# A change to a kernel

A Trainium2 kernel in Tile for eight cores. Each change is traced through the code before it is run; then its result is given, and at the end why.

## The inputs

From the reference program:

~~~python
D_MODEL = 1024
BATCH = 1
SEQ = 256
DEPTH = 2
D_PLE = 256
D_POOL = 512
D_CONV = D_MODEL - D_POOL
POOL_WINDOWS = (2, 4, 8, 16)
N_POOL_GROUPS = len(POOL_WINDOWS)
POOL_GROUP_DIM = D_POOL // N_POOL_GROUPS
CONV_WIDTH = 31
D_IN_PROJ = D_POOL + 2 * D_CONV
D_FF_DENSE = 2816
N_EXPERTS = 8
TOP_K = 2
D_FF_EXPERT = 3584
N_DENSE = (DEPTH + 1) // 2
N_MOE = DEPTH // 2
DEEPNORM_ALPHA = (2.0 * DEPTH) ** 0.25
DEEPNORM_BETA = (8.0 * DEPTH) ** -0.25
LN_EPS = 1e-5
kernel_name = "hybrid_pool_conformer_moe_deepnorm"
_drawn_inputs = setup_float32
def setup_float32(seed: int = 0) -> dict:
    key = jax.random.key(0)
    ks = iter(jax.random.split(key, 32))
    f32 = jnp.float32
    def nrm(shape, scale):
        return jax.random.normal(next(ks), shape, f32) * scale
    def gain(shape):
        return 1.0 + nrm(shape, 0.02)
    L = DEPTH
    return {
        "x": nrm((BATCH, SEQ, D_MODEL), 1.0),
        "p": nrm((DEPTH, BATCH, SEQ, D_PLE), 1.0),
        "w_in": nrm((L, D_MODEL, D_IN_PROJ), D_MODEL ** -0.5),
        "pool_w": nrm((L, N_POOL_GROUPS, POOL_GROUP_DIM, POOL_GROUP_DIM), POOL_GROUP_DIM ** -0.5),
        "pool_scale": gain((L, D_POOL)),
        "conv_w": nrm((L, CONV_WIDTH, D_CONV), CONV_WIDTH ** -0.5),
        "conv_b": nrm((L, D_CONV), 0.02),
        "conv_ln_g": gain((L, D_CONV)),
        "conv_ln_b": nrm((L, D_CONV), 0.02),
        "conv_pw": nrm((L, D_CONV, D_CONV), D_CONV ** -0.5),
        "w_out": nrm((L, D_MODEL, D_MODEL), DEEPNORM_BETA * D_MODEL ** -0.5),
        "ln1_g": gain((L, D_MODEL)),
        "ln1_b": nrm((L, D_MODEL), 0.02),
        "dense_w1": nrm((N_DENSE, D_MODEL, D_FF_DENSE), D_MODEL ** -0.5),
        "dense_w3": nrm((N_DENSE, D_MODEL, D_FF_DENSE), D_MODEL ** -0.5),
        "dense_w2": nrm((N_DENSE, D_FF_DENSE, D_MODEL), DEEPNORM_BETA * D_FF_DENSE ** -0.5),
        "router_w": nrm((N_MOE, D_MODEL, N_EXPERTS), D_MODEL ** -0.5),
        "exp_w1": nrm((N_MOE, N_EXPERTS, D_MODEL, D_FF_EXPERT), D_MODEL ** -0.5),
        "exp_w3": nrm((N_MOE, N_EXPERTS, D_MODEL, D_FF_EXPERT), D_MODEL ** -0.5),
        "exp_w2": nrm((N_MOE, N_EXPERTS, D_FF_EXPERT, D_MODEL), DEEPNORM_BETA * D_FF_EXPERT ** -0.5),
        "ln2_g": gain((L, D_MODEL)),
        "ln2_b": nrm((L, D_MODEL), 0.02),
        "ple_gate_w": nrm((L, D_MODEL, D_MODEL), D_MODEL ** -0.5),
        "ple_w": nrm((L, D_PLE, D_MODEL), DEEPNORM_BETA * D_PLE ** -0.5),
    }
def setup_float32(seed=0):
    import zlib
    import numpy as np
    out = dict(_drawn_inputs(seed))
    spreads = {}
    factors = {'pool_scale': 7.327, 'conv_b': 5.899, 'conv_ln_g': 7.109, 'conv_ln_b': 8.0}
    for name, (base, spread) in spreads.items():
        noise = np.random.default_rng([zlib.crc32(name.encode()), seed]).standard_normal(out[name].shape)
        drawn = base * np.exp(spread * noise) if base else spread * noise
        out[name] = __import__('jax').numpy.asarray(drawn.astype(out[name].dtype))
    for name, factor in factors.items():
        out[name] = (out[name] * factor).astype(out[name].dtype)
    return out
def setup_inputs():
    return {k: jnp.asarray(v).astype(jnp.bfloat16) for k, v in setup_float32(0).items()}
~~~

## The kernel

This version passes the check below. Lines that stand in the diff are not repeated here, as marked.

~~~python
import numpy as np
import ml_dtypes
from concourse import mybir
import concourse.bass as bass
ACT = mybir.ActivationFunctionType
OP = mybir.AluOpType
BF = mybir.dt.bfloat16
F32 = mybir.dt.float32
F32R = mybir.dt.float32r
AX = mybir.AxisListType
ALPHA = 4.0 ** 0.25
EPS = 1e-5
G = [list(range(8))]
def input_shard_spec():
    c = ("core_a", "core_b", "hbm")
    return {
        "pool_w": (None, ("core_a", "core_b"), None, "hbm"),
        "pool_scale": (None, c),
        "conv_w": (None, None, c),
        "conv_b": (None, c),
        "dense_w1": (None, None, c),
        "dense_w3": (None, None, c),
        "dense_w2": (None, c, None),
        "exp_w1": (None, c, None, None),
        "exp_w3": (None, c, None, None),
        "exp_w2": (None, c, None, None),
    }
def _consts():
    bf = ml_dtypes.bfloat16
    ident = np.eye(128, dtype=np.float32)
    band = np.zeros((4, 128, 2, 256), np.float32)
    for g, w in enumerate((2, 4, 8, 16)):
        m = np.zeros((256, 256), np.float32)
        for t in range(256):
            lo = max(0, t - w + 1)
            m[lo : t + 1, t] = 1.0 / min(t + 1, w)
            m[t, t] -= 1.0
        band[g] = m.reshape(2, 128, 256).transpose(1, 0, 2)
    tri = np.triu(np.ones((128, 128), np.float32), 1)
    iota = np.broadcast_to(np.arange(256, dtype=np.float32), (128, 256))
    misc = np.concatenate([ident, tri, iota], axis=1).astype(bf)
    return misc, band.astype(bf)
def kernel(tc, ins, outs):
    nc = tc.nc
    misc_np, band_np = _consts()
    misc_d = nc.inline_tensor(misc_np, name="c_misc")
    band_d = nc.inline_tensor(band_np, name="c_band")
# ... lines 48 to 53 stand in the diff
        d = nc.sync.dma_start(out=out, in_=in_)
        chain.append(d)
        return d
    def wload(out, in_):
# ... lines 58 to 63 stand in the diff
    with ExitStack() as es:
        cp = es.enter_context(tc.sbuf_pool(name="const", bufs=1))
        wp = es.enter_context(tc.sbuf_pool(name="wts", bufs=1))
        ap = es.enter_context(tc.sbuf_pool(name="act", bufs=1))
        a2 = es.enter_context(tc.sbuf_pool(name="act2", bufs=2))
        xp = es.enter_context(tc.sbuf_pool(name="xch", bufs=4))
# ... lines 70 to 79 stand in the diff
        tri = misc[:, 128:256]
        iota = misc[:, 256:512]
        win, winp = [None] * 2, [None] * 2
        def load_win(i, f):
            w = wp.tile([128, 8, 128], BF, name="win_vg", tag="win_vg")
            src = ins["w_in"][i].rearrange("(k p) c -> p k c", p=128)
            f(w[:, :, 0:64], src[:, :, bass.ds(pid * 64 + 512, 64)])
            f(w[:, :, 64:128], src[:, :, bass.ds(pid * 64 + 1024, 64)])
            wpl = wp.tile([128, 8, 128], BF, name="win_p", tag="win_p")
# ... lines 89 to 116 stand in the diff
            wload(t[:], ins["pool_w"][i, 0])
            plw[i] = t
            t = wp.tile([128, 8, 1024], BF, name="WM", tag="WM")
            wload(t[64:128, :, 0:512], ins["conv_pw"][i].rearrange("(r p) c -> p r c", p=64))
            srcw = ins["w_out"][i, 0:512].rearrange("(r p) c -> p r c", p=64)
            for h in range(2):
                wload(t[0:64, 4 * h : 4 * h + 4], srcw[:, 4 * h : 4 * h + 4])
            WM[i] = t
            t = wp.tile([128, 4, 1024], BF, name="WC", tag="WC")
            srcw = ins["w_out"][i, 512:1024].rearrange("(k p) c -> p k c", p=128)
            for h in range(2):
                wload(t[:, 2 * h : 2 * h + 2], srcw[:, 2 * h : 2 * h + 2])
            WC[i] = t
        load_mix(0)
        DN = wp.tile([128, 8704], BF, name="DN", tag="DN")
        dw1 = DN[:, 0:2816].rearrange("p (k c) -> p k c", k=8)
        dw3 = DN[:, 2816:5632].rearrange("p (k c) -> p k c", k=8)
        dw2 = DN[:, 5632:8704].rearrange("p (k c) -> p k c", k=3)
        wload(dw1, ins["dense_w1"][0].rearrange("(k p) c -> p k c", p=128))
        wload(dw3, ins["dense_w3"][0].rearrange("(k p) c -> p k c", p=128))
        wload(dw2[:, 0:2, :], ins["dense_w2"][0, 0:256].rearrange("(k p) c -> p k c", p=128))
        wload(dw2[0:96, 2, :], ins["dense_w2"][0, 256:352])
        def load_ple(i, tg, tp):
            g = wp.tile([128, 8, 1024], BF, name="gw", tag=tg)
            gsrc = ins["ple_gate_w"][i].rearrange("(k p) c -> p k c", p=128)
            for q in range(4):
                wload(g[:, 2 * q : 2 * q + 2], gsrc[:, 2 * q : 2 * q + 2])
            w = wp.tile([128, 2, 1024], BF, name="pw", tag=tp)
            wload(w[:], ins["ple_w"][i].rearrange("(k p) c -> p k c", p=128))
            return g, w
        ones512 = cp.tile([128, 128], BF, name="ones512")
        nc.vector.memset(ones512[:], 1.0 / 512)
        ones1024 = cp.tile([128, 128], BF, name="ones1024")
        nc.vector.memset(ones1024[:], 1.0 / 1024)
# ... lines 151 to 206 stand in the diff
                inc = cc.remote_dma_broadcast_einops(out, in_, remote_sem=recv, **kw)
                cc.wait_inc(recv, inc, acquire=[out])
        def coll_tok(out, in_):
            with tc.collective(replica_groups=G, shared_outs=[out], sems=1) as cc:
                (recv,) = cc.sems
                inc = 0
                for b in range(2):
                    inc += cc.remote_dma_broadcast_einops(
                        out[:, b], in_[16 * b : 16 * b + 16], remote_sem=recv, repeat="R j f -> S (R j) f"
                    )
                cc.wait_inc(recv, inc, acquire=[out])
        def own_tokens(X, dst):
            v = X[:].rearrange("p k (b r j) -> p k b r j", b=2, r=8)
            dv = dst[:].rearrange("p k (b j) -> p k b j", b=2)
            for b in range(2):
                nc.vector.tensor_copy(dv[:, :, b, :], v[:, :, b, bass.ds(pidv, 1), :].rearrange("p k o j -> p k (o j)"))
        def ln_tail(sl, z, T, g, b, out, tag):
# ... lines 224 to 248 stand in the diff
            nc.gpsimd.memset(V2[:, 0:30], 0.0)
            nc.gpsimd.memset(V2[64:128, 284:288], 0.0)
# ... lines 251 to 282 stand in the diff
            for r in range(8):
                nc.tensor.matmul(T[:, 1, :], ones512[64:128], sq[64:128, r, :], start=False, stop=(r == 7), skip_group_check=True)
            pm = pp.tile([128, 8, 32], F32, name="pm", tag="mm")
            for m in range(8):
                for r in range(8):
                    nc.tensor.matmul(
                        pm[:, m, :], WM[i][0:64, r, m * 128 : (m + 1) * 128], YA[0:64, r, :],
                        start=(m == 0 and r == 0), stop=False, skip_group_check=True,
                    )
            sn = ap.tile([128, 8, 32], F32, name="sn", tag="sn")
# ... lines 293 to 298 stand in the diff
                    nc.tensor.matmul(
                        pc[:, m, :], WM[i][64:128, r, m * 128 : (m + 1) * 128], s[64:128, r, :],
                        start=(m == 0 and r == 0), stop=(m == 3 and r == 7), skip_group_check=True,
                    )
            yv = ap.tile([128, 4, 32], BF, name="yv", tag="yv")
            nc.vector.tensor_copy(yv[:], pc[:])
            for m in range(8):
                for k in range(4):
                    nc.tensor.matmul(
                        pm[:, m, :], WC[i][:, k, m * 128 : (m + 1) * 128], yv[:, k, :],
                        start=False, stop=(m == 7 and k == 3), skip_group_check=True,
                    )
            return resid_ln(xo[:], pm[:], 0, i)
        def resid_ln(xf, pm, jn, i):
            z = ap.tile([128, 8, 32], F32, name="z", tag="z")
            nc.vector.scalar_tensor_tensor(z[:], xf, ALPHA, pm, OP.mult, OP.add)
            sq = ap.tile([128, 8, 32], BF, name="sq", tag="sq")
            nc.scalar.activation(sq[:], z[:], ACT.Square)
            zb = ap.tile([128, 8, 32], BF, name="zb", tag="zb")
            nc.vector.tensor_copy(zb[:], z[:])
            T = pp.tile([128, 2, 32], F32, name="T", tag="mm")
            for r in range(8):
                nc.tensor.matmul(T[:, 0, :], ones1024[:], zb[:, r, :], start=(r == 0), stop=False, skip_group_check=True)
            for r in range(8):
                nc.tensor.matmul(T[:, 1, :], ones1024[:], sq[:, r, :], start=False, stop=(r == 7), skip_group_check=True)
            xo = a2.tile([128, 8, 32], F32, name="xn", tag="xn")
            c0 = jn * 32 + i * 8
            ln_tail(slice(0, 128), z[:], T[:], VA[:, c0 : c0 + 8], VA[:, c0 + 16 : c0 + 24], xo[:], "r")
            xb = a2.tile([128, 8, 32], BF, name="xb", tag="xb")
            nc.scalar.copy(xb[:], xo[:])
# ... lines 329 to 334 stand in the diff
                nc.tensor.matmul(ps[:], ident, rc[:, r, :], start=(r == 0), stop=(r == 7))
# ... lines 336 to 342 stand in the diff
        coll(X1[:].rearrange("p r k t -> p r (k t)"), x1b[:].rearrange("p k t -> p (k t)"), repeat="R p f -> S p R f")
        h = ap.tile([128, 3, 256], BF, name="h", tag="hd")
        for m in range(3):
            mm = 128 if m < 2 else 96
            h13 = pp.tile([128, 2, 256], F32, name="h13", tag="mm")
            for j, w in enumerate((dw1, dw3)):
                for k in range(8):
                    nc.tensor.matmul(
                        h13[0:mm, j, :].rearrange("p (r t) -> p r t", r=8), w[:, k, m * 128 : m * 128 + mm], X1[:, :, k, :],
                        start=(k == 0), stop=(k == 7),
                    )
            sl = a2.tile([128, 256], F32, name="sl", tag="sl")
            nc.scalar.activation(sl[0:mm], h13[0:mm, 0, :], ACT.Silu)
            nc.vector.tensor_mul(h[0:mm, m, :], sl[0:mm], h13[0:mm, 1, :])
        def evac_pf(pf, pa, c2):
            o = pf[:].rearrange("p s (m t) -> p m s t", m=8)[:, 2 * c2 : 2 * c2 + 2]
            src = pa[:].rearrange("p j (s t) -> p j s t", s=8)
            if c2 % 2 == 0:
                nc.vector.tensor_copy(o, src)
            else:
                nc.scalar.copy(o, src)
        pf = xp.tile([128, 8, 256], BF, name="pf", tag="X")
        for c2 in range(4):
            pa = pp.tile([128, 2, 256], F32, name="pa", tag="mm")
            for j in range(2):
                c = c2 * 2 + j
                for m in range(3):
                    mm = 128 if m < 2 else 96
                    nc.tensor.matmul(pa[:, j, :], dw2[0:mm, m, c * 128 : (c + 1) * 128], h[0:mm, m, :], start=(m == 0), stop=(m == 2))
            evac_pf(pf, pa, c2)
        ew = []
        NB = 8
        def load_exp(c):
            a = ep.tile([128, 8, 256], BF, name="ew1", tag="ew1")
            b = ep.tile([128, 8, 256], BF, name="ew3", tag="ew3")
            e2 = ep.tile([128, 2, 1024], BF, name="ew2", tag="ew2")
            for t, n in ((a, "exp_w1"), (b, "exp_w3")):
                wload(t[:], ins[n][0, 0, :, c * 256 : (c + 1) * 256].rearrange("(k p) f -> p k f", p=128))
            wload(e2[:], ins["exp_w2"][0, 0, c * 256 : (c + 1) * 256, :].rearrange("(k p) f -> p k f", p=128))
            ew.append((a, b, e2))
        for c in range(4):
            load_exp(c)
        def ple(i, x2, x2b, gw, pw, out):
            pTo = ap.tile([128, 2, 32], BF, name="pTo", tag="pTo")
            own_tokens(pT[i], pTo)
            pq = pp.tile([128, 8, 32], F32, name="pq1", tag="mm")
            for m in range(8):
                for k in range(2):
                    nc.tensor.matmul(
                        pq[:, m, :], pw[:, k, m * 128 : (m + 1) * 128], pTo[:, k, :],
                        start=(m == 0 and k == 0), stop=(m == 7 and k == 1), skip_group_check=True,
                    )
            pg = pp.tile([128, 8, 32], F32, name="pg1", tag="mm")
            for m in range(8):
                for k in range(8):
                    nc.tensor.matmul(
                        pg[:, m, :], gw[:, k, m * 128 : (m + 1) * 128], x2b[:, k, :],
                        start=(m == 0 and k == 0), stop=(m == 7 and k == 7), skip_group_check=True,
                    )
            tg = ap.tile([128, 8, 32], F32, name="tg1", tag="tg")
            nc.scalar.activation(tg[:], pg[:], ACT.Tanh, scale=0.5)
            t2 = ap.tile([128, 8, 32], F32, name="t21", tag="t2")
            nc.vector.scalar_tensor_tensor(t2[:], tg[:], 1.0, pq[:], OP.add, OP.mult)
            nc.vector.tensor_add(out, x2[:], t2[:])
            return t2
        ps = reduce_scatter(pf)
        x2, x2b = resid_ln(x1[:], ps, 1, 0)
        x3b = ap.tile([128, 8, 32], BF, name="x3b", tag="x3b")
        t2 = ple(0, x2, x2b, gw0, pw0, x3b[:])
        x3 = ap.tile([128, 8, 32], F32, name="x3", tag="xo")
        nc.vector.tensor_add(x3[:], x2[:], t2[:])
        X3 = xp.tile([128, 8, 8, 32], BF, name="X3", tag="X")
        coll(X3[:].rearrange("p r k t -> p r (k t)"), x3b[:].rearrange("p k t -> p (k t)"), repeat="R p f -> S p R f")
        load_mix(1)
        for c in range(4, 6):
            load_exp(c)
# ... lines 419 to 430 stand in the diff
        pty = pp.tile([32, 8, 128], BF, name="pty", tag="mm")
# ... lines 432 to 441 stand in the diff
        i8 = ap.tile([32, 8], mybir.dt.uint32, name="i8", tag="i8")
        nc.vector.max(m8[:], L[:])
        nc.vector.max_index(i8[:], m8[:], L[:])
        i8f = ap.tile([32, 8], F32, name="i8f", tag="i8f")
        nc.vector.tensor_copy(i8f[:], i8[:])
        dm = ap.tile([32, 1], F32, name="dm", tag="dm")
        nc.vector.tensor_sub(dm[:], m8[:, 0:1], m8[:, 1:2])
        th = ap.tile([32, 1], F32, name="th", tag="th")
        nc.scalar.activation(th[:], dm[:], ACT.Tanh, scale=0.5)
        w12 = ap.tile([32, 2], F32, name="w12", tag="w12")
        nc.vector.tensor_scalar(w12[:, 0:1], th[:], 0.5, 0.5, OP.mult, OP.add)
        nc.vector.tensor_scalar(w12[:, 1:2], th[:], -0.5, 0.5, OP.mult, OP.add)
        ga = ap.tile([32, 8], F32, name="ga", tag="ga")
        gb = ap.tile([32, 8], F32, name="gb", tag="gb")
        nc.vector.tensor_scalar(ga[:], iota[0:32, 0:8], i8f[:, 0:1], w12[:, 0:1], OP.is_equal, OP.mult)
# ... lines 457 to 463 stand in the diff
        nc.vector.tensor_scalar(mk[:], gate[:], 0.0, None, OP.is_gt)
        mkb = ap.tile([128, 2], BF, name="mkb", tag="mkb")
        nc.vector.tensor_copy(mkb[:], mk[:])
        pr = pp.tile([128, 4], F32, name="pr", tag="mm")
        nc.tensor.matmul(pr[:, 2:3], onesb[:], mkb[:, 0:1], start=True, stop=False, skip_group_check=True)
        nc.tensor.matmul(pr[:, 2:3], onesb[:], mkb[:, 1:2], start=False, stop=False, skip_group_check=True)
# ... lines 470 to 513 stand in the diff
            h13 = hps[f % 3]
# ... lines 515 to 523 stand in the diff
        def down(f, hh):
            e2 = ew[f // 2][2]
            ff = f % 2
            for q in range(2):
                nc.tensor.matmul(
                    po[:, 0, q * 512 : (q + 1) * 512], hh[:, 0:128], e2[:, ff, q * 512 : (q + 1) * 512],
                    start=(f == 0), stop=(f == NF - 1), skip_group_check=True,
# ... lines 531 to 537 stand in the diff
        for f in range(NF):
            hh = up(f)
            if prev is not None:
                down(f - 1, prev)
                if f % 2 == 0 and (f - 1) // 2 + NB < 14:
                    load_exp((f - 1) // 2 + NB)
            prev = hh
        down(NF - 1, prev)
        ptS = pp.tile([128, 2, 256], BF, name="ptS", tag="mm")
        for jb in range(2):
            for b in range(2):
                nc.tensor.transpose(ptS[:, jb, b * 128 : (b + 1) * 128], Pg[:, b, jb * 128 : (jb + 1) * 128], ident)
        Sm = ap.tile([128, 2, 256], BF, name="Sm", tag="Sm")
        for jb in range(2):
            nc.scalar.copy(
                Sm[:, jb].rearrange("p (s b j) -> p b s j", s=8, b=2), ptS[:, jb].rearrange("p (b s j) -> p b s j", s=8, b=2)
            )
        O = xp.tile([128, 2, 1024], BF, name="O", tag="X")
        for jb in range(2):
            nc.vector.tensor_copy(O[:, jb, 0:512], po[:, jb, 0:512])
            nc.scalar.copy(O[:, jb, 512:1024], po[:, jb, 512:1024])
        pf = xp.tile([128, 8, 256], BF, name="pf2", tag="X")
        for c2 in range(4):
            pa = pp.tile([128, 2, 256], F32, name="pa2", tag="mm")
            for j in range(2):
                c = c2 * 2 + j
                for jb in range(2):
                    nc.tensor.matmul(pa[:, j, :], O[:, jb, c * 128 : (c + 1) * 128], Sm[:, jb, :], start=(jb == 0), stop=(jb == 1))
            evac_pf(pf, pa, c2)
        ps = reduce_scatter(pf)
        y2, y2b = resid_ln(y1[:], ps, 1, 1)
        y3b = ap.tile([128, 8, 32], BF, name="y3b", tag="x3b")
        ple(1, y2, y2b, gw1, pw1, y3b[:])
        pt = pp.tile([32, 8, 128], BF, name="ptf", tag="mm")
        for k in range(8):
            nc.tensor.transpose(pt[:, k, :], y3b[:, k, :], ident)
        ot = ap.tile([32, 8, 128], BF, name="ot", tag="yt")
        nc.scalar.copy(ot[:, 0:4], pt[:, 0:4])
        nc.vector.tensor_copy(ot[:, 4:8], pt[:, 4:8])
        OUT = xp.tile([128, 2, 1024], BF, name="OUT", tag="X")
        coll_tok(OUT[:], ot[:].rearrange("p k c -> p (k c)"))
        ov = outs[0][0].rearrange("(b p) c -> p b c", p=128)
        nc.sync.dma_start(out=ov[:, 0, :], in_=OUT[:, 0])
        nc.scalar.dma_start(out=ov[:, 1, :], in_=OUT[:, 1])
~~~

## The check

Each version is built for the chip and then run in the instruction-level simulator with its race detector on. The run must end, and the outputs must be finite and agree with the reference within bounds. A version can fail by a data race, a semaphore race, a deadlock, NaN or inf, wrong values, a read of memory that it has not written, or a refusal by the build. The simulator fills memory that was never written with NaN and refuses most reads of bytes that still belong to an earlier tile. Tile gives a tile its slot at its first write; tiles of one tag take their slots in the order in which the code first writes them, while other ready work may be reordered; a deadlock over slots is found when the kernel is built. The race detector takes semaphore waits and drains, with what follows from them, as order. Queue order serves between TensorE's matmuls and transposes, except in the row-tile case below; on another engine it does not order a compute instruction's write after an earlier compute instruction's read, whatever the distance. It also counts as data races, when nothing orders them, two engines on one PSUM bank and 32-partition quadrant, reads included; two matmuls from different row tiles of one tiling mode into one bank and quadrant; and two Pool instructions in which different Q7 cores both read or both write the same 16 partitions, the cores being counted from each operand's start partition. A wait on an engine's compute instruction covers its earlier compute instructions. Most reads of SBUF or PSUM bytes last written under another tensor's name are refused, padding included.

## Change 1, to the kernel above

~~~diff
--- before.py
+++ after.py
@@ -48,6 +48,7 @@
     pid = nc.sync.partition_id()
     pidv = nc.vector.partition_id()
     chain = []
+    gates = []
     DEPTH = 3
     SY = mybir.DependencyInfo(mybir.DependencyClass.Sync, mybir.DependencyReason.DATA)
     def load(out, in_):
@@ -58,6 +59,8 @@
         d = nc.sync.dma_start(out=out, in_=in_)
         if len(chain) >= DEPTH:
             tc.add_manual_dep(d.ins, chain[-DEPTH].ins.name, SY, reason="pace")
+        while gates:
+            tc.add_manual_dep(d.ins, gates.pop().ins.name, SY, reason="gate")
         chain.append(d)
         return d
     from contextlib import ExitStack
@@ -70,10 +73,11 @@
         ep = es.enter_context(tc.sbuf_pool(name="exp", bufs=8))
         pp = es.enter_context(tc.psum_pool(name="ps", bufs=4))
         acc_p = es.enter_context(tc.psum_pool(name="psacc", bufs=1))
+        nc.scalar.preload_act_table(ACT.Silu)
         x_nat = xp.tile([128, 2, 1024], BF, name="x_nat", tag="X")
         xv = ins["x"][0].rearrange("(b p) c -> p b c", p=128)
         misc = cp.tile([128, 512], BF, name="misc")
-        load(misc[:], misc_d[:, :])
+        nc.scalar.dma_start(out=misc[:], in_=misc_d[:, :])
         for b in range(2):
             load(x_nat[:, b, :], xv[:, b, :])
         ident = misc[:, 0:128]
@@ -89,28 +93,23 @@
             f(wpl[:], src[:, :, bass.ds((pid // 2) * 128, 128)])
             win[i], winp[i] = w, wpl
         load_win(0, load)
-        cw = cp.tile([16, 2, 128], BF, name="cw")
-        nc.vector.memset(cw[:], 0.0)
-        for i in range(2):
-            fl = ins["conv_w"][i].flatten()
-            nc.scalar.dma_start(out=cw[0:15, i, :], in_=fl[0 : 15 * 128].rearrange("(k f) -> k f", k=15))
-            nc.scalar.dma_start(out=cw[15:16, i, 0:64], in_=fl[15 * 128 : 31 * 64].unsqueeze(0))
+        cw = cp.tile([31, 2, 64], BF, name="cw")
+        nc.scalar.dma_start(out=cw[:], in_=ins["conv_w"].rearrange("i k c -> k i c"))
+        band = cp.tile([128, 2, 256], BF, name="band")
+        load(band[:], band_d[bass.ds(pid // 2, 1), :, :, :].rearrange("o p b t -> p (o b) t"))
         vecB = cp.tile([36, 128], BF, name="vecB")
-        nc.vector.memset(vecB[:], 0.0)
-        nc.scalar.dma_start(out=vecB[32:34, 0:64], in_=ins["conv_b"][:, :])
-        nc.scalar.dma_start(out=vecB[34:36, 0:64], in_=ins["pool_scale"][:, :])
+        nc.gpsimd.memset(vecB[:], 0.0)
+        nc.gpsimd.dma_start(out=vecB[32:34, 0:64], in_=ins["conv_b"][:, :])
+        nc.gpsimd.dma_start(out=vecB[34:36, 0:64], in_=ins["pool_scale"][:, :])
         for j, n in enumerate(("conv_ln_g", "conv_ln_b")):
-            nc.scalar.dma_start(out=vecB[16 * j : 16 * j + 16, 64:128], in_=ins[n].rearrange("i (r c) -> (i r) c", c=64))
+            nc.gpsimd.dma_start(out=vecB[16 * j : 16 * j + 16, 64:128], in_=ins[n].rearrange("i (r c) -> (i r) c", c=64))
         vecA = cp.tile([64, 128], BF, name="vecA")
         for j, n in enumerate(("ln1_g", "ln1_b", "ln2_g", "ln2_b")):
-            nc.scalar.dma_start(out=vecA[16 * j : 16 * j + 16, :], in_=ins[n].rearrange("i (k c) -> (i k) c", c=128))
+            nc.gpsimd.dma_start(out=vecA[16 * j : 16 * j + 16, :], in_=ins[n].rearrange("i (k c) -> (i k) c", c=128))
         p_nat = cp.tile([128, 2, 2, 256], BF, name="p_nat")
-        for i in range(2):
-            nc.scalar.dma_start(out=p_nat[:, i], in_=ins["p"][i, 0].rearrange("(b t) c -> t b c", t=128))
+        nc.gpsimd.dma_start(out=p_nat[:], in_=ins["p"][:, 0].rearrange("i (b t) c -> t i b c", t=128))
         rw8 = cp.tile([8, 128, 8], BF, name="rw8")
-        nc.scalar.dma_start(out=rw8[:], in_=ins["router_w"][0].rearrange("(k p) e -> k p e", p=128))
-        band = cp.tile([128, 2, 256], BF, name="band")
-        load(band[:], band_d[bass.ds(pid // 2, 1), :, :, :].rearrange("o p b t -> p (o b) t"))
+        nc.gpsimd.dma_start(out=rw8[:], in_=ins["router_w"][0].rearrange("(k p) e -> k p e", p=128))
         plw, WM, WC = [None] * 2, [None] * 2, [None] * 2
         def load_mix(i):
             t = wp.tile([128, 64], BF, name="plw", tag="plw")
@@ -151,56 +150,68 @@
         onesb = cp.tile([128, 128], BF, name="onesb")
         nc.vector.memset(onesb[:], 1.0)
         po = acc_p.tile([128, 2, 1024], F32, name="po")
-        nc.vector.memset(po[:, 1, :], 0.0)
+        sls = []
+        for q in range(3):
+            t = cp.tile([128, 256], F32, name=f"esl{q}")
+            nc.gpsimd.memset(t[:], 0.0)
+            sls.append(t)
+        I2 = cp.tile([128, 64], BF, name="I2")
+        nc.vector.tensor_add(I2[:], ident[:, 0:64], ident[:, 64:128])
+        wT = cp.tile([128, 2, 16], BF, name="wT")
+        nc.vector.memset(wT[:], 0.0)
+        D = []
+        def build_D(i, eng):
+            d = cp.tile([128, 16, 64], BF, name=f"D{i}")
+            eng.tensor_tensor(
+                d[:],
+                I2[:].unsqueeze(1).to_broadcast([128, 16, 64]),
+                wT[:, i, :].unsqueeze(2).to_broadcast([128, 16, 64]),
+                OP.mult,
+            )
+            D.append(d)
         X = xp.tile([128, 8, 256], BF, name="X0", tag="X")
         for q in range(4):
             pt = pp.tile([128, 2, 256], BF, name="pt", tag="mm")
-            for k2 in range(2):
-                for b in range(2):
+            for b in range(2):
+                for k2 in range(2):
                     k = q * 2 + k2
                     nc.tensor.transpose(pt[:, k2, b * 128 : (b + 1) * 128], x_nat[:, b, k * 128 : (k + 1) * 128], ident)
             if q % 2 == 0:
                 nc.vector.tensor_copy(X[:, 2 * q : 2 * q + 2, :], pt[:])
             else:
                 nc.scalar.copy(X[:, 2 * q : 2 * q + 2, :], pt[:])
-        pt = pp.tile([128, 64], BF, name="ptv", tag="mm")
-        nc.tensor.transpose(pt[:], vecA[:], ident[0:64, 0:64])
+        pt = pp.tile([64, 2, 32], BF, name="ptc", tag="mm")
+        for i in range(2):
+            nc.tensor.transpose(pt[:, i, 0:31], cw[:, i, :], ident[0:31, 0:31])
+        nc.scalar.mul(wT[0:64, :, :], pt[:].rearrange("p i (k o) -> p i k o", o=2)[:, :, :, 0], 0.5)
+        nc.scalar.mul(wT[64:128, :, 0:15], pt[:, :, 0:30].rearrange("p i (k o) -> p i k o", o=2)[:, :, :, 1], 0.5)
+        build_D(0, nc.vector)
         VA = cp.tile([128, 64], F32, name="VA")
-        nc.vector.tensor_copy(VA[:], pt[:])
-        pt = pp.tile([128, 36], BF, name="ptv", tag="mm")
-        nc.tensor.transpose(pt[:], vecB[:], ident[0:36, 0:36])
         VB = cp.tile([128, 36], F32, name="VB")
-        nc.vector.tensor_copy(VB[:], pt[:])
-        I2 = cp.tile([128, 64], BF, name="I2")
-        nc.vector.tensor_add(I2[:], ident[:, 0:64], ident[:, 64:128])
-        D = []
-        for i in range(2):
-            pt = pp.tile([128, 16], BF, name="ptc", tag="mm")
-            nc.tensor.transpose(pt[:], cw[:, i, :], ident[0:16, 0:16])
-            wT = cp.tile([128, 16], BF, name=f"wT{i}")
-            nc.scalar.mul(wT[:], pt[:], 0.5)
-            d = cp.tile([128, 16, 64], BF, name=f"D{i}")
-            nc.vector.tensor_tensor(
-                d[:],
-                I2[:].unsqueeze(1).to_broadcast([128, 16, 64]),
-                wT[:].unsqueeze(2).to_broadcast([128, 16, 64]),
-                OP.mult,
-            )
-            D.append(d)
         pT = []
-        for i in range(2):
-            pt = pp.tile([128, 2, 256], BF, name="ptp", tag="mm")
-            for k in range(2):
-                for b in range(2):
-                    nc.tensor.transpose(pt[:, k, b * 128 : (b + 1) * 128], p_nat[:, i, b, k * 128 : (k + 1) * 128], ident)
-            t = cp.tile([128, 2, 256], BF, name=f"pT{i}")
-            nc.scalar.mul(t[:], pt[:], 0.5)
-            pT.append(t)
-        pt = pp.tile([128, 8, 8], BF, name="ptr", tag="mm")
-        for e in range(8):
-            nc.tensor.transpose(pt[:, e, :], rw8[:, :, e], ident[0:8, 0:8])
         rwf = cp.tile([128, 8, 8], F32, name="rwf")
-        nc.vector.tensor_copy(rwf[:].rearrange("p k e -> p e k"), pt[:])
+        def params_b():
+            pt = pp.tile([128, 36], BF, name="ptv", tag="mm")
+            nc.tensor.transpose(pt[:], vecB[:], ident[0:36, 0:36])
+            nc.vector.tensor_copy(VB[:], pt[:])
+        def params():
+            pt = pp.tile([128, 64], BF, name="ptv", tag="mm")
+            nc.tensor.transpose(pt[:], vecA[:], ident[0:64, 0:64])
+            nc.vector.tensor_copy(VA[:], pt[:])
+            for i in range(2):
+                pt = pp.tile([128, 2, 256], BF, name="ptp", tag="mm")
+                for k in range(2):
+                    for b in range(2):
+                        nc.tensor.transpose(pt[:, k, b * 128 : (b + 1) * 128], p_nat[:, i, b, k * 128 : (k + 1) * 128], ident)
+                t = cp.tile([128, 2, 256], BF, name=f"pT{i}")
+                nc.scalar.mul(t[:], pt[:], 0.5)
+                pT.append(t)
+            pt = pp.tile([128, 8, 8], BF, name="ptr", tag="mm")
+            for e in range(8):
+                nc.tensor.transpose(pt[:, e, :], rw8[:, :, e], ident[0:8, 0:8])
+            nc.vector.tensor_copy(rwf[:].rearrange("p k e -> p e k"), pt[:])
+            build_D(1, nc.gpsimd)
+            nc.vector.memset(po[:, 1, :], 0.0)
         def coll(out, in_, **kw):
             with tc.collective(replica_groups=G, shared_outs=[out], sems=1) as cc:
                 (recv,) = cc.sems
@@ -224,25 +235,26 @@
             n_ = sl.stop - sl.start
             bt = lambda a: a.unsqueeze(1).to_broadcast([n_, 8, 32])
             bc = lambda a: a.unsqueeze(2).to_broadcast([n_, 8, 32])
-            mq = ap.tile([128, 2, 32], F32, name="mq", tag="mq")[sl]
-            nc.vector.tensor_copy(mq, T)
+            mm = ap.tile([128, 32], F32, name="mm", tag="mm")[sl]
+            nc.vector.tensor_copy(mm, T[:, 0, :])
             ve = ap.tile([128, 32], F32, name="ve", tag="ve")[sl]
-            nc.vector.tensor_mul(ve, mq[:, 0, :], mq[:, 0, :])
-            nc.vector.scalar_tensor_tensor(ve, mq[:, 1, :], EPS, ve, OP.add, OP.subtract)
+            nc.vector.tensor_mul(ve, mm, mm)
+            nc.vector.scalar_tensor_tensor(ve, T[:, 1, :], EPS, ve, OP.add, OP.subtract)
             nc.vector.tensor_scalar(ve, ve, EPS, None, OP.max)
             sd = ap.tile([128, 32], F32, name="sd", tag="sd")[sl]
             nc.scalar.activation(sd, ve, ACT.Sqrt)
+            nc.scalar.preload_act_table(ACT.Silu)
             nz = ap.tile([128, 8, 32], F32, name="nz", tag="nz")[sl]
-            nc.vector.tensor_sub(nz, z, bt(mq[:, 0, :]))
-            nc.vector.tensor_mul(nz, nz, bc(g))
+            nc.vector.tensor_sub(nz, z, bt(mm))
             rs = ap.tile([128, 32], F32, name="rs", tag="rs")[sl]
             nc.vector.reciprocal(rs, sd)
+            nc.vector.tensor_mul(nz, nz, bc(g))
             nc.vector.tensor_mul(nz, nz, bt(rs))
             nc.vector.tensor_add(out, nz, bc(b))
-        def mixer(i, X, xo):
+        def mixer(i, xk, n4, xo, post):
             pvg = pp.tile([128, 256], F32, name="pvg", tag="mm")
             for k in range(8):
-                nc.tensor.matmul(pvg[:], win[i][:, k, :], X[:, k, :], start=(k == 0), stop=(k == 7))
+                nc.tensor.matmul(n4(pvg[:]), win[i][:, k, :], xk(k), start=(k == 0), stop=(k == 7))
             sg = ap.tile([64, 256], F32, name="sg", tag="sg")
             nc.scalar.activation(sg[:], pvg[64:128, :], ACT.Tanh, scale=0.5)
             V2 = ap.tile([128, 288], BF, name="V2", tag="V2")
@@ -251,32 +263,34 @@
             nc.gpsimd.memset(V2[0:64, 284:288], 0.0)
             nc.vector.scalar_tensor_tensor(V2[0:64, 30:286], sg[:], 1.0, pvg[0:64, :], OP.add, OP.mult)
             nc.vector.tensor_copy(V2[64:128, 29:285], V2[0:64, 30:286])
-            pu = pp.tile([128, 2, 128], F32, name="pu", tag="mm")
-            for b in range(2):
-                for k in range(8):
-                    nc.tensor.matmul(pu[:, b, :], X[:, k, b * 128 : (b + 1) * 128], winp[i][:, k, :], start=(k == 0), stop=(k == 7))
-            u = ap.tile([128, 2, 128], BF, name="u", tag="u")
+            pu = pp.tile([128, 256], F32, name="pu", tag="mm")
+            for k in range(8):
+                nc.tensor.matmul(n4(pu[:]), winp[i][:, k, :], xk(k), start=(k == 0), stop=(k == 7))
+            u = ap.tile([128, 256], BF, name="u", tag="u")
             nc.scalar.copy(u[:], pu[:])
             py = pp.tile([64, 256], F32, name="py", tag="mm")
             for k in range(16):
                 nc.tensor.matmul(py[:], D[i][:, k, :], V2[:, 2 * k : 2 * k + 256], start=(k == 0), stop=(k == 15))
-            pd = pp.tile([128, 256], F32, name="pd", tag="mm")
+            pd = pp.tile([128, 2, 64], F32, name="pd", tag="mm")
             for b in range(2):
-                nc.tensor.matmul(pd[:], u[:, b, :], band[:, b, :], start=(b == 0), stop=(b == 1))
-            d = ap.tile([128, 256], BF, name="d", tag="d")
+                nc.tensor.matmul(pd[:, b, :], u[:, b * 128 : (b + 1) * 128], plw[i][:], start=(b == 0), stop=(b == 1), skip_group_check=True)
+            d = ap.tile([128, 2, 64], BF, name="d", tag="d")
             nc.vector.tensor_copy(d[:], pd[:])
             ym = ap.tile([128, 8, 32], BF, name="ym", tag="ym")
+            post()
+            nc.scalar.preload_act_table(ACT.Sqrt)
             perm = lambda a: a.rearrange("p s (b j) -> p b s j", b=2)
             nat = lambda a: a.rearrange("p (b s j) -> p b s j", b=2, s=8)
             nc.scalar.activation(perm(ym[64:128]), nat(py[:]), ACT.Identity, bias=VB[0:64, 32 + i : 33 + i])
             ppo = pp.tile([64, 256], F32, name="ppo", tag="mm")
-            nc.tensor.matmul(ppo[:], plw[i][:], d[:], start=True, stop=True)
+            for b in range(2):
+                nc.tensor.matmul(ppo[:], d[:, b, :], band[:, b, :], start=(b == 0), stop=(b == 1))
             nc.vector.tensor_scalar(perm(ym[0:64]), nat(ppo[:]), VB[0:64, 34 + i : 35 + i], None, OP.mult)
             YA = a2.tile([128, 8, 32], BF, name="YA", tag="YA")
             coll(YA[:], ym[:], rearrange="R p S t -> S p R t")
             yc = YA[64:128]
             sq = ap.tile([128, 8, 32], BF, name="sqc", tag="sq")
-            nc.scalar.activation(sq[64:128], yc, ACT.Square)
+            gates.append(nc.scalar.activation(sq[64:128], yc, ACT.Square))
             T = pp.tile([128, 2, 32], F32, name="Tc", tag="mm")
             for r in range(8):
                 nc.tensor.matmul(T[:, 0, :], ones512[64:128], YA[64:128, r, :], start=(r == 0), stop=False, skip_group_check=True)
@@ -293,6 +307,7 @@
             ln_tail(slice(64, 128), yc, T[64:128], VB[64:128, i * 8 : i * 8 + 8], VB[64:128, 16 + i * 8 : 24 + i * 8], sn[64:128], "c")
             s = ap.tile([128, 8, 32], BF, name="s", tag="s")
             nc.scalar.activation(s[64:128], sn[64:128], ACT.Silu)
+            nc.scalar.preload_act_table(ACT.Sqrt)
             pc = pp.tile([128, 4, 32], F32, name="pc", tag="mm")
             for m in range(4):
                 for r in range(8):
@@ -329,6 +344,7 @@
             return xo, xb
         def reduce_scatter(pf_bf):
             rc = xp.tile([128, 8, 256], BF, name="rc", tag="X")
+            nc.scalar.preload_act_table(ACT.Sqrt)
             coll(rc[:], pf_bf[:], rearrange="R p S t -> S p R t")
             ps = pp.tile([128, 256], F32, name="rs_ps", tag="mm")
             for r in range(8):
@@ -336,7 +352,8 @@
             return ps[:].rearrange("p (m t) -> p m t", m=8)
         xf0 = ap.tile([128, 8, 32], F32, name="xo", tag="xo")
         own_tokens(X, xf0)
-        x1, x1b = mixer(0, X, xf0)
+        x1, x1b = mixer(0, lambda k: X[:, k, :], lambda a: a, xf0, params_b)
+        params()
         gw0, pw0 = load_ple(0, "WM", "WC")
         load_win(1, wload)
         X1 = xp.tile([128, 8, 8, 32], BF, name="X1", tag="X")
@@ -419,12 +436,9 @@
         gw1, pw1 = load_ple(1, "DN", "pw1")
         for c in range(6, NB):
             load_exp(c)
-        X3n = xp.tile([128, 8, 256], BF, name="X3n", tag="X")
         X3v = X3[:].rearrange("p r k (b j) -> p k b r j", b=2)
-        X3w = X3n[:].rearrange("p k (b r j) -> p k b r j", b=2, r=8)
-        for q in range(8):
-            (nc.vector.tensor_copy, nc.scalar.copy, nc.gpsimd.tensor_copy)[q % 2](X3w[:, q], X3v[:, q])
-        y1, y1b = mixer(1, X3n, x3)
+        n4 = lambda a: a.rearrange("p (b r j) -> p b r j", b=2, r=8)
+        y1, y1b = mixer(1, lambda k: X3v[:, k], n4, x3, lambda: None)
         pl = pp.tile([32, 8], F32, name="pl", tag="mm")
         for k in range(8):
             nc.tensor.matmul(pl[:], y1[:, k, :], rwf[:, k, :], start=(k == 0), stop=(k == 7))
@@ -432,10 +446,8 @@
         for k in range(8):
             nc.tensor.transpose(pty[:, k, :], y1b[:, k, :], ident)
         yt = ap.tile([32, 8, 128], BF, name="yt", tag="yt")
-        nc.scalar.copy(yt[:, 0:4], pty[:, 0:4])
-        nc.vector.tensor_copy(yt[:, 4:8], pty[:, 4:8])
-        XT = xp.tile([128, 2, 1024], BF, name="XT", tag="X")
-        coll_tok(XT[:], yt[:].rearrange("p k c -> p (k c)"))
+        nc.scalar.copy(yt[:, 0:5], pty[:, 0:5])
+        nc.vector.tensor_copy(yt[:, 5:8], pty[:, 5:8])
         L = ap.tile([32, 8], F32, name="L", tag="L")
         nc.vector.tensor_copy(L[:], pl[:])
         m8 = ap.tile([32, 8], F32, name="m8", tag="m8")
@@ -457,7 +469,22 @@
         nc.vector.tensor_scalar(gb[:], iota[0:32, 0:8], i8f[:, 1:2], w12[:, 1:2], OP.is_equal, OP.mult)
         nc.vector.tensor_add(ga[:], ga[:], gb[:])
         GA = ap.tile([128, 2, 8], F32, name="GA", tag="GA")
-        coll_tok(GA[:], ga[:])
+        XT = xp.tile([128, 2, 1024], BF, name="XT", tag="X")
+        ytf = yt[:].rearrange("p k c -> p (k c)")
+        with tc.collective(replica_groups=G, shared_outs=[XT[:], GA[:]], sems=2) as cc:
+            sx, sg = cc.sems
+            ix = ig = 0
+            for b in range(2):
+                ix += cc.remote_dma_broadcast_einops(XT[:, b], ytf[16 * b : 16 * b + 16], remote_sem=sx, repeat="R j f -> S (R j) f")
+            for b in range(2):
+                ig += cc.remote_dma_broadcast_einops(GA[:, b], ga[16 * b : 16 * b + 16], remote_sem=sg, repeat="R j f -> S (R j) f")
+            cc.wait_inc(sg, ig, acquire=[GA[:]])
+            cc.wait_inc(sx, ix, acquire=[XT[:]])
+        hps = []
+        for q in range(3):
+            t = pp.tile([128, 2, 256], F32, name="eh13", tag="mm")
+            nc.vector.memset(t[:], 0.0)
+            hps.append(t)
         gate = ap.tile([128, 2], F32, name="gate", tag="gate")
         nc.vector.tensor_copy(gate[:], GA[:, :, bass.ds(pidv, 1)].rearrange("p b o -> p (b o)"))
         mk = ap.tile([128, 2], F32, name="mk", tag="mk")
@@ -470,44 +497,47 @@
         nc.tensor.matmul(pr[:, 0:1], tri, mkb[:, 0:1], start=False, stop=False, skip_group_check=True)
         nc.tensor.matmul(pr[:, 1:2], onesb[:], mkb[:, 0:1], start=False, stop=False, skip_group_check=True)
         nc.tensor.matmul(pr[:, 1:2], tri, mkb[:, 1:2], start=False, stop=True, skip_group_check=True)
-        rk = ap.tile([128, 2], F32, name="rk", tag="rk")
-        nc.vector.scalar_tensor_tensor(rk[:], pr[:, 0:2], 1.0, mk[:], OP.add, OP.mult)
-        nc.vector.tensor_scalar(rk[:], rk[:], -1.0, None, OP.add)
         cnt = ap.tile([1, 2], mybir.dt.int32, name="cnt", tag="cnt")
         cf = ap.tile([1, 2], F32, name="cf", tag="cf")
         nc.vector.tensor_scalar(cf[:, 0:1], pr[0:1, 2:3], 1.0, None, OP.max)
         nc.vector.tensor_scalar(cf[:, 1:2], pr[0:1, 2:3], 128.0, 511.0, OP.is_gt, OP.mult)
         nc.vector.tensor_scalar(cf[:, 1:2], cf[:, 1:2], 1.0, None, OP.add)
         nc.vector.tensor_copy(cnt[:], cf[:])
-        rn = nc.tensor.value_load(cnt[0:1, 0:1], min_val=1, max_val=256)
-        rb = nc.tensor.value_load(cnt[0:1, 1:2], min_val=1, max_val=512)
-        sr_n = nc.tensor.shape_register(0)
-        sr_b = nc.tensor.shape_register(1)
-        nc.tensor.move_shape([sr_n, sr_b], [[(1, rn)], [(1, rb)]])
+        rk = ap.tile([128, 2], F32, name="rk", tag="rk")
+        nc.vector.scalar_tensor_tensor(rk[:], pr[:, 0:2], 1.0, mk[:], OP.add, OP.mult)
+        nc.vector.tensor_scalar(rk[:], rk[:], -1.0, None, OP.add)
+        dyn = {}
+        for en, eng in (("pe", nc.tensor), ("act", nc.scalar), ("dve", nc.vector)):
+            rn = eng.value_load(cnt[0:1, 0:1], min_val=1, max_val=256)
+            if en == "pe":
+                rb = eng.value_load(cnt[0:1, 1:2], min_val=1, max_val=512)
+                regs = [eng.shape_register(0), eng.shape_register(1)]
+                eng.move_shape(regs, [[(1, rn)], [(1, rb)]])
+            else:
+                regs = [eng.shape_register(0), eng.shape_register(1)]
+                eng.move_shape(regs, [[(1, rn)], [(1, rn), (256, 2)]])
+            dyn[en] = regs
+        dy = lambda a, en, j=0: a.shape_from_register(dyn[en][j])
         P = ap.tile([128, 2, 256], BF, name="P", tag="P")
         Pg = ap.tile([128, 2, 256], BF, name="Pg", tag="Pg")
         for b in range(2):
             nc.vector.tensor_scalar(P[:, b, :], iota, rk[:, b : b + 1], None, OP.is_equal)
         for b in range(2):
-            nc.vector.tensor_scalar(Pg[:, b, :], iota, rk[:, b : b + 1], gate[:, b : b + 1], OP.is_equal, OP.mult)
+            nc.gpsimd.tensor_scalar(Pg[:, b, :], iota, rk[:, b : b + 1], gate[:, b : b + 1], OP.is_equal, OP.mult)
         XG = xp.tile([128, 8, 256], BF, name="XG", tag="X")
         for kp in range(4):
-            pa = pp.tile([128, 2, 256], F32, name="pxg", tag="mm")
+            if kp < 2:
+                pa = po[:, 0, kp * 512 : (kp + 1) * 512].rearrange("p (j t) -> p j t", j=2)
+            else:
+                pa = pp.tile([128, 2, 256], F32, name="pxg", tag="mm")[:]
             for j in range(2):
                 k = kp * 2 + j
                 for b in range(2):
-                    nc.tensor.matmul(pa[:, j, :], XT[:, b, k * 128 : (k + 1) * 128], P[:, b, :], start=(b == 0), stop=(b == 1))
+                    nc.tensor.matmul(dy(pa[:, j, :], "pe"), XT[:, b, k * 128 : (k + 1) * 128], dy(P[:, b, :], "pe"), start=(b == 0), stop=(b == 1))
             if kp % 2 == 0:
-                nc.vector.tensor_copy(XG[:, 2 * kp : 2 * kp + 2, :], pa[:])
+                nc.vector.tensor_copy(dy(XG[:, 2 * kp : 2 * kp + 2, :], "dve", 1), dy(pa, "dve", 1))
             else:
-                nc.scalar.copy(XG[:, 2 * kp : 2 * kp + 2, :], pa[:])
-        hps = []
-        for q in range(3):
-            t = pp.tile([128, 2, 256], F32, name="eh13", tag="mm")
-            nc.vector.memset(t[:], 0.0)
-            hps.append(t)
-        dyn = lambda a: a.shape_from_register(sr_n)
-        dyb = lambda a: a.shape_from_register(sr_b)
+                nc.scalar.activation(dy(XG[:, 2 * kp : 2 * kp + 2, :], "act", 1), dy(pa, "act", 1), ACT.Copy)
         NF = 28
         def up(f):
             a, b3, _ = ew[f // 2]
@@ -515,9 +545,9 @@
             ff = f % 2
             for j, w in enumerate((a, b3)):
                 for k in range(8):
-                    nc.tensor.matmul(dyn(h13[:, j, :]), w[:, k, ff * 128 : (ff + 1) * 128], dyn(XG[:, k, :]), start=(k == 0), stop=(k == 7))
-            sl = a2.tile([128, 256], F32, name="esl", tag="sl")
-            nc.scalar.activation(sl[:], h13[:, 0, :], ACT.Silu)
+                    nc.tensor.matmul(dy(h13[:, j, :], "pe"), w[:, k, ff * 128 : (ff + 1) * 128], dy(XG[:, k, :], "pe"), start=(k == 0), stop=(k == 7))
+            sl = sls[f % 3]
+            nc.scalar.activation(dy(sl[:], "act"), dy(h13[:, 0, :], "act"), ACT.Silu)
             hh = a2.tile([128, 256], BF, name="ehh", tag="ehh")
             nc.vector.tensor_mul(hh[:], sl[:], h13[:, 1, :])
             return hh
@@ -531,7 +561,7 @@
                 )
             for q in range(2):
                 nc.tensor.matmul(
-                    dyb(po[:, 1, q * 512 : (q + 1) * 512]), hh[:, 128:256], dyb(e2[:, ff, q * 512 : (q + 1) * 512]),
+                    dy(po[:, 1, q * 512 : (q + 1) * 512], "pe", 1), hh[:, 128:256], dy(e2[:, ff, q * 512 : (q + 1) * 512], "pe", 1),
                     start=(f == 0), stop=(f == NF - 1), skip_group_check=True,
                 )
         prev = None
~~~

### Trace

1. The hunks in order.
 - `gates` list, and a `while gates` dependency in `wload`: sync queue only.
 - `preload_act_table(ACT.Silu)`; `misc` now loaded on the scalar queue.
 - `cw` becomes [31,2,64]; `band` loaded earlier; the vecB, vecA, p_nat and rw8 loads move to the gpsimd queue.
 - Setup: `sls` (3 x 1 KiB), `wT` and `build_D` are added. The writes of `VB` go into `params_b`; those of `VA`, `pT`, `rwf`, `D[1]` and `po[:, 1, :]` go into `params`.
 - `ln_tail`: `mq` becomes `mm`, and T[:, 1, :] is read from PSUM.
 - - `mixer`: new arguments `xk, n4, post`; pooling reordered through pu, pd and ppo; a gate is appended.
 - `reduce_scatter`: a table preload.
 - Call sites: `mixer(0, ..., params_b)` then `params()`; `X3n` is dropped.
 - yt split 5/3; XT and GA share one collective with two semaphores; `hps` is allocated before `pr`.
 - Shape registers on PE, ACT and DVE; XG is filled partly through `po`; Silu uses dynamic shapes.

2. Gates. `d` waits on the Square activation of `sq[64:128]`. The first wload after mixer 0's gate is in `load_ple(0, "WM", "WC")`; after mixer 1's it is a `load_exp` in the expert loop. Could the gated load feed the Square? The Square needs only YA, whose collective is coded earlier, and both loads come later. No cycle.

3. Conv taps. conv_w per core is [2,31,64], so "i k c -> k i c" gives [31,2,64], matching `cw`. The transposes write pt[:, i, 0:31]. By the Trainium skill's PSUM page, a 2-byte transpose with an odd count zeroes the following half-word, here slot 31. The reads with o=0 take 0,2,...,30 (16 values), and the read of 0:30 with o=1 takes 1,...,29 (15 values). Slot 31 is never read, and wT[64:128, :, 15] stays at the memset's zero. This is the old tap layout. Closed.

4. Pooling. pd[:, b, :] = u[:, b block].T @ plw, [128 tokens, 64]; ppo sums d[:, b].T @ band[:, b], [64,256]. By associativity this equals the old plw.T (u band). For pd, b=0 has start and clears the bits of the bank in every quadrant; b=1 has no start, finds clear bits at other columns and overwrites. Closed by the skill's rule on disjoint columns.

5. `n4` for i=1: X3 strides are r 256, k 32, b 16, j 1. `X3v[:, k]` is p b r j, and pvg split as (b r j) is natural token order. That is three free dims, 256 columns, the same count on both sides.

6. Parameters: each moved write is placed against its first reader. `VB` is now written in `params_b`, run by `post()` inside mixer 0. Its readers are `bias=VB[0:64, 32 + i : 33 + i]`, the ppo scaling and the conv `ln_tail`, all after `post()`. Closed. mm slots there: pvg, pu, py, pd fill four; ptv takes pvg's slot after V2 is formed, and ppo takes pu's after u. No cycle.

7. `VA` is allocated by `VA = cp.tile([128, 64], F32, name="VA")`. Its only write is now `nc.vector.tensor_copy(VA[:], pt[:])` inside `params()`. The call order is `x1, x1b = mixer(0, lambda k: X[:, k, :], lambda a: a, xf0, params_b)` and then `params()`. Does mixer 0 read VA? It ends in `return resid_ln(xo[:], pm[:], 0, i)`, and `resid_ln` calls `ln_tail(slice(0, 128), z[:], T[:], VA[:, c0 : c0 + 8], VA[:, c0 + 16 : c0 + 24], xo[:], "r")`. With jn=0 and i=0, c0=0: it reads VA[:, 0:8] in `nc.vector.tensor_mul(nz, nz, bc(g))` and VA[:, 16:24] in `nc.vector.tensor_add(out, nz, bc(b))`. Both are traced before the write.

8. Can something else write VA first? `post` in mixer 0 is `params_b`, which writes only VB. The old write after the `ptv` transpose of vecA is deleted in the setup hunk. The unprinted lines are unchanged and cannot call `params`, a new name. Dependencies are traced in program order, so the later copy becomes a write after the read, not its producer. VA has not even received a slot, since that comes with the first write. The read therefore meets bytes that nobody has written under this name, on every schedule.

9. Other names in `params`: pT is first read in `ple(0, ...)`, rwf in the router, D[1] in mixer 1, and po[:, 1, :] is next written by `down(0, ...)`. All come after `params()`. Closed.

10. The shared collective: `sx` receives only the two XT broadcasts and `sg` only the two GA ones, each waited to its own sum. No wait can be met by the other's increments.

11. mm slots late: three `hps` tiles stay live to the loop's end, leaving one slot. pr uses it, then pxg for kp=2 after rk and cf have read pr, then pxg for kp=3, then ptS. The kp=0,1 halves go to po[:, 0], banks free until `down(0, ...)`. Slots come from a free pool, so this rotates without a cycle.

12. Dynamic shapes: XG is written for rn columns of each k by DVE and ACT, and read for rn columns by PE, all loaded from the same `cnt`. Columns beyond rn are never read. `tensor_mul(hh[:], sl[:], h13[:, 1, :])` reads all 256, but `sls` and `hps` were memset to zero. The order of the pairs in `[(1, rn), (256, 2)]` does not matter, since source and destination have equal strides. Closed.

13. `ln_tail`'s `scalar_tensor_tensor(ve, T[:, 1, :], EPS, ve, ...)` has one PSUM input, which the Trainium skill's limit of one PSUM tensor input per VectorE instruction allows. Pg on gpsimd is SBUF only.

14. Weighing: the one fault found is the read of VA in mixer 0's residual layer norm before `params()` writes it. It is certain on every schedule and comes before the expert code. The forecast is a refused read of unwritten memory; if the read were let through, its NaN fill would spread to x1, but the read itself is met first.

Verdict before the run: it reads memory that it has not written, or goes out of bounds (chance of passing: 3 in 100).

### Result

The version read memory that it had not written, or went out of bounds.

~~~text
concourse.bass_interp.WorkerFailure: Worker process crashed during simulation: 1 (exit code 1), 2 (exit code 1), 3 (exit code 1), 4 (exit code 1), 5 (exit code 1), 6 (exit code 1), 7 (exit code 1), 8 (exit code 1)
Worker 1 raised RuntimeError: Attempt to read data for sbuf tensor VA_215 (id: 30) accessed memory that's uninitialized
(The other workers' errors are in this exception's `raised`, and on stderr.)
~~~

## Trying a fix

Step 7 of the trace found this fault, and the message names its tile: VA_215 is `VA`, read as an SBUF tensor in mixer 0's `resid_ln` before `params()` writes it. A repair must write `VA` earlier; `params_b`, passed as `post`, suits, leaving the other parameters deferred.

~~~diff
--- before.py
+++ after.py
@@ -195,8 +195,8 @@
             nc.tensor.transpose(pt[:], vecB[:], ident[0:36, 0:36])
             nc.vector.tensor_copy(VB[:], pt[:])
-        def params():
             pt = pp.tile([128, 64], BF, name="ptv", tag="mm")
             nc.tensor.transpose(pt[:], vecA[:], ident[0:64, 0:64])
             nc.vector.tensor_copy(VA[:], pt[:])
+        def params():
             for i in range(2):
                 pt = pp.tile([128, 2, 256], BF, name="ptp", tag="mm")
~~~

`post()` now writes all 64 columns of `VA` before `resid_ln` reads them. Mixer 0 gains one `mm` tile between `pd` and `ppo`. `pvg`, `pu` and `pd` have their readers coded before `post()`, so three slots come free while `py` waits for `VB`, and no cycle follows. The remaining risk is a fault that the first read hid: the later dynamic shapes, the Pool `Pg`, or rounding that moves a routing choice. Chance of passing: 84 in 100.

The patched version passed the check.

The run confirms the cure: `VA` now has its producer coded ahead of `resid_ln`, and the added `mm` tile brings no deadlock. It does not prove any other hunk alone, and the patched version was not run on a chip. The patch gives up part of the deferral: the transpose of `vecA` precedes the `ppo` matmuls in the TensorE queue, so they also wait for the `vecA` loads. Any place traced before the call of `resid_ln` in mixer 0 would put the write ahead of the read as well.

## Why change 1 failed

The deciding rule comes from the code and the message: a tile's write must be traced before its first read, since Tile orders a later write behind the read instead of making it the producer. Before the change, the copy stood in the setup, ahead of the mixer. A chip would be harmed too (not run): the gain and bias of the first residual layer norm would be whatever bytes SBUF held.

The trace in hindsight. The forecast was right. Steps 7 and 8 decided it, and both hold. Step 6 is right about the readers of `VB`, but its "ptv takes pvg's slot after V2 is formed, and ppo takes pu's after u" is a guess, since the code gives only four "mm" slots handed out from a free pool. Its conclusion needs only that early tiles are released, which their readers show; the patched version adds one more "mm" tile there and still builds. Step 11 needs no such guess: the three `hps` tiles hold three of the four slots, and `pr` and the two `pxg` tiles take the one left in turn. Only its "then ptS" is open, since `ptS` may take that slot or one that an `hps` tile has given back. The patched version keeps the gates, conv taps, pooling order, `n4` views, shared collective, late "mm" tiles, dynamic shapes and `ln_tail`, so the conclusions of steps 2 to 5 and 10 to 13 are borne out in the simulator, together and not one by one.

To carry over. When setup writes of a constant tile are moved into a helper called later, list every reader of that tile, including those inside functions called before the helper, and check that the write is traced ahead of the first.
